# A change to a kernel

A Trainium2 kernel in raw Bass. Each change is traced through the code before it is run; then its result is given, and at the end why.

## The inputs

From the reference program:

~~~python
D_MODEL = 1024
BATCH = 1
SEQ = 512
DEPTH = 1
CHUNK = 64
N_META = 16
PAD = CHUNK - N_META
A_KDIM = 128
A_HEADS = D_MODEL // A_KDIM
A_FDIM = A_HEADS * A_KDIM
A_WIDTH = D_MODEL // 2
A_VDIM = A_WIDTH // A_HEADS
POOL_WINDOWS = (2, 4, 8, 16)
B_GROUPS = 4
B_WIDTH = D_MODEL // 2
B_GDIM = B_WIDTH // B_GROUPS
N_BRANCH = 2
SPLITS = (A_FDIM, 2 * A_FDIM, 2 * A_FDIM + A_WIDTH, 2 * A_FDIM + 2 * A_WIDTH,
          2 * A_FDIM + 2 * A_WIDTH + B_WIDTH, 2 * A_FDIM + 2 * A_WIDTH + B_WIDTH + D_MODEL)
IN_COLS = 2 * A_FDIM + 2 * A_WIDTH + B_WIDTH + N_BRANCH * D_MODEL
D_FF = ((8 * D_MODEL // 3 + 127) // 128) * 128
CONV_W = 3
EPS = 1e-6
DEPTH_2 = 2
HEAD_DIM = 64
N_Q_HEADS = 12
N_KV_HEADS_A = 4
N_MEM_HEADS = 4
N_MEM = 256
MIX_WIDTH = (N_Q_HEADS + N_MEM_HEADS) * HEAD_DIM
W_IN_A = (N_Q_HEADS + 2 * N_KV_HEADS_A + N_MEM_HEADS) * HEAD_DIM
W_IN_B = (3 * N_Q_HEADS + N_MEM_HEADS) * HEAD_DIM
WINDOW = 128
BLOCK = 128
GRID_W = 64
NA_ROWS_MAX = 8
NA_COLS = 16
def setup_inputs(seed=0):
    out = dict(first_inputs(seed))
    for name, value in second_inputs(seed + 1).items():
        if name != "x":
            out[name + "_2"] = value
    return out
def setup_inputs(seed=0):
    import zlib
    import numpy as np
    out = dict(_drawn_inputs(seed))
    spreads = {}
    factors = {'b_f': 8.0,
     'head_norm_g': 2.733,
     'conv_b': 8.0,
     'norm_mix_2': 6.479,
     'norm_ffn_2': 2.726,
     'norm_mem_2': 8.0,
     'norm_final_2': 2.875,
     'sink_a_2': 4.831}
    for name, (base, spread) in spreads.items():
        noise = np.random.default_rng([zlib.crc32(name.encode()), seed]).standard_normal(out[name].shape)
        drawn = base * np.exp(spread * noise) if base else spread * noise
        out[name] = __import__('jax').numpy.asarray(drawn.astype(out[name].dtype))
    for name, factor in factors.items():
        out[name] = (out[name] * factor).astype(out[name].dtype)
    return out
~~~

## The kernel

This version passes the check below. Parts that the changes do not touch are left out, as marked.

~~~python
from contextlib import ExitStack
import concourse.bass as bass
from concourse import mybir
from concourse.alu_op_type import AluOpType as ALU
ACT = mybir.ActivationFunctionType
AX = mybir.AxisListType
F32 = mybir.dt.float32
F32R = mybir.dt.float32r
U8 = mybir.dt.uint8
P = 128
D = 1024
KD = D // P
SEQ = 512
META = 16
T1 = META + SEQ
HALF = T1 // 2
EPS = 1e-6
HEADS = D // P
VD = 64
WIDTH = D // 2
LEVELS = 7
CHUNKS = SEQ // P
PADC = 16
# ... lines 24 to 27 left out
HD = 64
QH = 12
KVA = 4
MH = 4
AH = QH + MH
NMEM = 256
GRID_R, GRID_C = 8, 64
BC = GRID_C // 4
NEG = -1e30
SLOT = FH * P
UNIT = KD * P
def columns():
    at, n = {}, 0
    for name, width in (("lb0", 8), ("lb1", 8), ("norm1", 8), ("b_f", 8), ("head_g", 4), ("pool_scale", 4),
                        ("norm2", 8), ("conv_w", 3 * FT), ("conv_b", FT), ("final_g", 8), ("mix_g", 16),
                        ("ffn_g", 16), ("mem_g", 8), ("out_g", 8), ("sink", QH)):
        at[name] = n
# ... lines 45 to 48 left out
    at, n = {}, 0
    for name, width in (("ident", P), ("ones", P), ("pair_ones", P), ("restart", T1), ("first_counts", 64),
                        ("eps", 1), ("slopes", QH)):
        at[name] = n
# ... lines 53 to 55 left out
def build(nc, t):
    pc, cc = columns(), constant_columns()
    ctx = ExitStack()
    with ctx:
        def sem(name):
            return ctx.enter_context(nc.semaphore(name))
        fixed = [(nc.sbuf_usable_end - nc.sbuf_bytes_remaining + 31) // 32 * 32]
        def sb(at, name, shape, dt=F32):
            size = 1 if dt == U8 else 4
            for n in shape[1:]:
                size *= n
            x = nc.alloc_sbuf_tensor_at(name, shape, dt, offset=at[0])
            at[0] += (size + 31) // 32 * 32
            return x
        par = sb(fixed, "par", [P, pc["all"]])
        con = sb(fixed, "con", [P, cc["all"]])
        masks = sb(fixed, "masks", [P, LEVELS, P], U8)
# ... lines 73 to 78 stand in the diff
        w_lo = [sb(fixed, f"w_lo{i}", [P, SLOT], F32R) for i in range(2)]
        H = sb(fixed, "H", [P, KD, T1])
        z_hi = sb(fixed, "z_hi", [P, KD, T1], F32R)
        z_lo = sb(fixed, "z_lo", [P, KD, T1], F32R)
        region = fixed[0]
        at = [region]
        x_rows = sb(at, "x_rows", [P, CHUNKS, D])
        meta_rows = sb(at, "meta_rows", [META, D])
        at = [region]
        qf = sb(at, "qf", [P, 2 * HEADS, T1])
        gates = sb(at, "gates", [P, 2 * KD, T1])
        og = sb(at, "og", [P, 4, T1])
        pin = sb(at, "pin", [P, 4, PADC + T1])
        V = sb(at, "V", [P, CHUNKS, WIDTH])
        V0 = sb(at, "V0", [META, WIDTH])
        scratch = at[0]
        at = [scratch]
        sq = [sb(at, f"sq{i}", [P, T1]) for i in range(2)]
        acc = sb(at, "acc", [P, T1])
        rstd = sb(at, "rstd", [P, T1])
        sig = sb(at, "sig", [P, T1])
        z_now = [sq[0], sq[1], rstd, sig]
        row_scale = rstd
        mask_rows = nc.alloc_sbuf_tensor_at("mask_rows", [P, LEVELS * P], F32, offset=at[0])
        pool_a = sb(at, "pool_a", [P, PADC + T1])
        pool_b = sb(at, "pool_b", [P, PADC + T1])
        at = [scratch + 5 * 4 * T1]
# ... lines 106 to 112 stand in the diff
        g_hi = sb(at, "g_hi", [P, FH, T1], F32R)
        g_lo = sb(at, "g_lo", [P, FH, T1], F32R)
# ... lines 115 to 126 left out
        at = [scratch + 5 * 4 * T1]
# ... lines 128 to 136 left out
        at = [region]
# ... lines 138 to 141 left out
        at[0] = max(at[0], memory_end)
        bias = [sb(at, "bias0", [P, GRID_R * (48 + 32 + 32)])]
        rpb_raw = [sb(at, f"rpb_raw{i}", [P, GRID_R, 48]) for i in range(2)] + [rpb_last]
        assert at[0] <= scratch
        at = [fixed[0] - 2 * 4 * KD * T1]
        ls = [sb(at, f"ls{i}", [P, 4, 3 * P]) for i in range(3)]
        bias += [sb(at, f"bias{i}", [P, GRID_R * (48 + 32 + 32)]) for i in range(1, 3)]
        pts = [sb(at, f"pts{i}", [P, 3 * P]) for i in range(2)]
# ... lines 150 to 155 stand in the diff
        A = sb(at, "A", [P, T1])
        qe = sb(at, "qe", [P, SEQ])
# ... lines 158 to 163 stand in the diff
        dec = sb(at, "dec", [P, 4])
        vh = sb(at, "vh", [P, CHUNKS, VD])
# ... lines 166 to 171 stand in the diff
        def two(x):
            return x.rearrange("p (b n) -> p b n", b=2)
# ... lines 174 to 180 left out
        def halves(x, l):
            h = 2 ** l
            lo = 0 if l <= 3 else META
            v = x[:, lo:T1].rearrange("p (n s h) -> p n s h", s=2, h=h)
            return v[:, :, 0, :], v[:, :, 1, :], v[:, :, 0, h - 1:h].to_broadcast([P, (T1 - lo) // (2 * h), h])
        def right_halves(x, l):
            return x.rearrange("p (n s h) -> p n s h", s=2, h=2 ** l)[:, :, 1, :]
        def chunked(x, n):
            return x.rearrange("p (c t) -> p c t", c=n)
        x_loaded, const_loaded, late_loaded = [sem("x_loaded0"), sem("x_loaded1")], sem("const_loaded"), sem("late")
        w_loaded = [sem("w_loaded0"), sem("w_loaded1")]
        hi_done = sem("hi_done")
        lo_done = sem("lo_done")
        used = sem("used")
        ps_free = [sem(f"ps_free{i}") for i in range(2)]
# ... lines 196 to 198 left out
        def stage(prefix, *names):
            return {n: sem(f"{prefix}_{n}") for n in names}
        qs = stage("qf", "sig")
# ... lines 202 to 208 stand in the diff
        class Round:
            def __init__(self, sems, base):
# ... lines 211 to 252 left out
        for l in range(2):
            STREAM += [(f"qk{l}", (10, 14)[l], UNIT), (f"v{l}", (2, 8)[l], (UNIT, 2 * 384)[l]),
                       (f"out{l}", 8, UNIT)]
            for half in "ab":
                STREAM += [(f"up{l}_{half}", 2 * FH, UNIT), (f"down{l}_{half}", 8, SLOT)]
        UNITS, WIDTHS = {}, []
        for name, count, width in STREAM:
# ... lines 260 to 266 stand in the diff
                              [(f"qk{l}", (5, 7)[l], (5, 7)[l]), (f"out{l}", 4, 4)]
                              + [(f"{w}{l}_{h}", c, c) for h in "ab" for w, c in (("up", FH), ("down", 4))]]):
            FREED[name] = so_far
            so_far = (so_far[0] + a, so_far[1] + b)
        POOL_HEADS, NORM_HEADS = (0, 1, 2, 4), (3, 5, 7)
        def x_of(h, l):
            return X[(LEVELS * h + l) % 3]
# ... lines 274 to 324 left out
        def cols(w, c0, kt=KD, k0=0, width=P):
            return w[k0 * P:(k0 + kt) * P, bass.ds(c0, width)].rearrange("(k p) c -> p k c", p=P)
        def turn_of(level):
            return level + 1 if level <= 3 else level + 3
        @block.sync
        def _(sp):
# ... lines 331 to 359 left out
            for name, w in (("branch", w_branch), ("out", t["w_out"][0])):
                with sp.Fori(0, 4) as i:
                    n = UNITS[name] + 2 * i
                    load(n, 0, cols(w, i * (2 * P)))
# ... lines 364 to 370 stand in the diff
                    with sp.Fori(0, FH) as j:
                        n = UNITS[f"up{tag}_{half}"] + 2 * j
# ... lines 373 to 393 left out
            for l in range(2):
# ... lines 395 to 406 left out
                n, kt, width = UNITS[f"v{l}"], (4, 2)[l], (KVA * HD, 384)[l]
# ... lines 408 to 425 left out
        def _(pool):
# ... lines 427 to 441 left out
            for g, w in enumerate(WINDOWS):
# ... lines 443 to 455 left out
                pool.tensor_scalar(src[:, PADC + 16:], src[:, PADC + 16:], 1.0 / w, 1.0, ALU.mult, ALU.mult)\
                    .then_inc(pools["step"], 1)
                steps += 2
                pool.wait_ge(pools["step"], steps)
                pool.tensor_tensor(pin[:, g, PADC:], src[:, PADC:], pin[:, g, PADC:], ALU.subtract)\
# ... lines 461 to 480 stand in the diff
                head(h)
            def low(src, hi, lo, done):
                pool.tensor_tensor(lo, src, hi.bitcast(F32), ALU.subtract).then_inc(done, 1)
            for p in range(3):
                pool.wait_ge(oas["hi"], p + 5)
# ... lines 486 to 532 left out
        def _(act):
            def split_hi(n, s, width=UNIT):
                act.wait_ge(w_loaded[s], (n - s) * 8 + 16)
                act.wait_ge(used, n + 1)
                act.activation(w_hi[s][:, 0:width], raw[s][:, 0:width], ACT.Copy).then_inc(hi_done, 1)
# ... lines 538 to 572 left out
            def qf_step(h):
# ... lines 574 to 578 left out
                act.activation(two(qf[:, 2 * h + 1, :]), out528(1), ACT.Sigmoid, bias=vec("b_f", h))\
                   .then_inc(ps_free[1], 1)
            with act.Fori(0, HEADS) as h:
                qf_step(h)
            def logarithms(h):
# ... lines 584 to 599 stand in the diff
                for s in range(2):
# ... lines 601 to 623 stand in the diff
                act.activation(qe[:, :], A[:, META:], ACT.Exp).then_inc(mx["qe_exp"], 1)
                act.activation(dec[:, 0:3], A[:, META + P - 1:META + 3 * P:P], ACT.Exp).then_inc(mx["qe_exp"], 1)
                if h and h % 2 == 0:
# ... lines 627 to 635 stand in the diff
                    act.activation(two(pin[:, g, PADC:]), out528(0), ACT.Identity, scale=vec("pool_scale", g))\
# ... lines 637 to 649 stand in the diff
                    split_hi(n + 2 * h + 3, 1)
            def taken(p):
                act.wait_ge(mx["o"], 2 * p + 3)
                act.activation(qf[:, 4 * p, META:], ps[3][:, 0, :], ACT.Copy).then_inc(mx["o_read"], 1)
                act.activation(qf[:, 4 * p, 0:META], ps[3][:, 1, 96:96 + META], ACT.Copy).then_inc(mx["o_read"], 1)
# ... lines 655 to 657 left out
            def inverse(p, i):
                act.wait_ge(oas["sum"], p + 1)
                act.activation(two(qf[:, 4 * p + 2, :]), out528(i), ACT.Ln, scale=1.0 / VD, bias=eps)\
                   .then_inc(pools["free"], 1)
                act.wait_ge(pools["free"], (4, 6, 7, 8)[p])
                act.activation(qf[:, 4 * p + 2, :], qf[:, 4 * p + 2, :], ACT.Exp, scale=-0.5).then_inc(oas["inv"], 1)
# ... lines 664 to 681 stand in the diff
                    act.activation(gates[:, m, :], gates[:, m, :], ACT.Sigmoid).then_inc(brs["sig"], 1)
                    act.activation(gates[:, HEADS + m, :], gates[:, HEADS + m, :], ACT.Sigmoid)\
                       .then_inc(brs["sig"], 1)
                    split_hi(n + m + 2, s)
                    act.wait_ge(brs["mixed"], m + 3)
                    act.activation(mix_hi[:, m, :], zt[s][:, :], ACT.Copy).then_inc(brs["hi"], 1)
            def residual_squares(name, tokens, sems, g=None, g2=None, order=None):
                n, freed = UNITS[name], FREED[name]
                def one(m, s, width):
                    if sems:
                        act.wait_ge(ps_free[s], freed[s] + 2 + m // 2)
                        hi, x, square = z_hi[:, m, 0:tokens], h_tile(tokens, m), sq[s][:, 0:tokens]
# ... lines 694 to 696 left out
                                act.wait_ge(*sems.at("z_lo", m - 1))
                            act.activation(blocked(z), x, ACT.Identity, scale=g(m)).then_inc(sems["z"], 1)
                            act.wait_ge(*sems.at("z", m + 1))
                            act.activation(hi, z, ACT.Copy).then_inc(sems["z_hi"], 1)
                        elif g:
                            act.activation(hi, x, ACT.Identity, scale=g(m)).then_inc(sems["z_hi"], 1)
# ... lines 703 to 791 left out
            def layer(l):
# ... lines 793 to 837 left out
                def exps(h, r, memory, blocks):
                    for b in blocks:
                        lo, width = span(memory, b)
                        act.activation(ls[r][:, b, lo:lo + width], ls[r][:, b, lo:lo + width], ACT.Exp,
                                       bias=neg_max[r][:, b:b + 1], accum_out=row_sum[r][:, b:b + 1])\
                           .then_inc(s["exp"], 1)
                def copy(h, memory, b):
                    _, width = span(memory, b)
# ... lines 846 to 848 left out
                def step(h, r, n_, g):
                    mid, back = 1 <= n_ <= AH, 2 <= n_ < AH + 2
# ... lines 851 to 853 left out
                    if mid:
                        act.wait_ge(*s.at("neg", h))
                        if l == 0 and not memory:
                            act.activation(sink_exp[(r + 2) % 3][:, :], neg_max[(r + 2) % 3][:, :], ACT.Exp,
                                           bias=vec("sink", h - 1))
# ... lines 859 to 885 left out
        def _(dve):
            def split_lo(n, s, width=UNIT):
                dve.wait_ge(hi_done, n + 1)
                dve.tensor_tensor(w_lo[s][:, 0:width], raw[s][:, 0:width], w_hi[s][:, 0:width].bitcast(F32),
                                  ALU.subtract).then_inc(lo_done, 1)
            dve.wait_ge(const_loaded, 32)
# ... lines 892 to 897 stand in the diff
            dve.tensor_tensor(lbc[:, 1, :], lb1, lbc[:, 2, :], ALU.subtract).then_inc(lb_step, 1)
            dve.wait_ge(lb_step, 4)
            dve.tensor_tensor(lbc[:, 0, :], lbc[:, 2, :], lbc[:, 3, :], ALU.add).then_inc(lb_step, 1)
# ... lines 901 to 970 left out
            with dve.Fori(0, HEADS) as h:
                split_lo(n + 2 * h + 2, 0)
                dve.wait_ge(qs["sig"], h + 1)
                dve.tensor_tensor(two(qf[:, 2 * h, :]), out528(0), two(sig[:, :]), ALU.mult).then_inc(ps_free[0], 1)
                split_lo(n + 2 * h + 3, 1)
            def scan(h):
                dve.wait_ge(mx["ln"], h + 1)
# ... lines 978 to 1023 stand in the diff
                    dve.wait_ge(mx["exp"], h * LEVELS + l + 1)
                    dve.tensor_tensor(right, right, qright, ALU.mult).then_inc(mx["mul_r"], 1)
                def take(h, l):
                    tt = turn_of(l)
# ... lines 1028 to 1032 left out
                    dve.copy_predicated(taken, mask.to_broadcast([P, 4, P // (2 * w), w]),
                                        ps[2][:, tt % 2, 0:SEQ // 2].rearrange("p (c n h) -> p c n h", c=4, h=w))\
                       .then_inc(mx["score_read"], 1)
                s0 = ps[3][0:META, 1, :]
                def take_meta(l):
# ... lines 1038 to 1055 stand in the diff
                    split_lo(n + 2 * h + 1, 1)
                dve.wait_ge(mx["qe_exp"], 2 * h + 1)
                dve.tensor_tensor(qe[:, :], qe[:, :], qf[:, 2 * h, META:], ALU.mult).then_inc(mx["qe"], 1)
                dve.wait_ge(mx["o"], h + 1)
                dve.wait_ge(mx["turn"], 10 * h + 2)
                dve.tensor_tensor(chunked(sc[:, :], 4), chunked(ps[2][:, 0, :], 4),
# ... lines 1062 to 1067 stand in the diff
                sub(h, 4)
                mul_right(3)
                split_lo(n + 2 * h + 2, 0)
                take(h, 2)
                sub(h, 5)
# ... lines 1073 to 1078 stand in the diff
                sub(h, 6)
                take_meta(1)
# ... lines 1081 to 1086 left out
                for c in range(1, 4):
                    dve.wait_ge(mx["states"], 3 * h + c)
                    x = dve.scalar_tensor_tensor(st[:, c, :], st[:, c - 1, :], dec[:, c - 1:c],
                                                 ps[2][:, 0, c * VD:(c + 1) * VD], ALU.mult, ALU.add)
                    x.then_inc(mx["states"] if c < 3 else mx["score_read"], 1)
                take(h, 4)
                mul_right(6)
# ... lines 1094 to 1101 stand in the diff
                else:
                    take(h, 5)
                    take(h, 6)
            def scaled_pair(p):
                tile = qf[:, 4 * p, :]
                dve.wait_ge(oas["inv"], p + 1)
                dve.scalar_tensor_tensor(tile, tile, vec("head_g", p), qf[:, 4 * p + 2, :],
                                         ALU.mult, ALU.mult).then_inc(oas["scaled"], 1)
                dve.wait_ge(oas["scaled"], p + 1)
# ... lines 1111 to 1120 stand in the diff
            dve.tensor_tensor(z_lo[:, 3, :], qf[:, 12, :], z_hi[:, 3, :].bitcast(F32), ALU.subtract)\
               .then_inc(oas["last_lo"], 1)
            n = UNITS["branch"]
            with dve.Fori(0, 4) as i:
# ... lines 1125 to 1136 left out
            def residual(name, tokens, sems, g=None, twice=False, order_in=None, order_out=None):
# ... lines 1138 to 1142 left out
                def add(m, s, i):
# ... lines 1144 to 1155 left out
                if sems:
                    for m in range(8):
                        s = m % 2
                        add(m, s, m // 2)
                        if g:
                            lo, hi = z_lo[:, m, 0:tokens], z_hi[:, m, 0:tokens].bitcast(F32)
                            dve.wait_ge(ps_free[s], freed[s] + 2 + m // 2)
                            dve.wait_ge(*sems.at("z_hi", m + 1))
                            if order_out:
                                dve.tensor_tensor(lo, (ur, vr)[s][:, 0:tokens], hi, ALU.subtract)\
                                   .then_inc(sems["z_lo"], 1)
                            else:
                                dve.scalar_tensor_tensor(lo, h_tile(tokens, m), g(m), hi, ALU.mult, ALU.subtract)\
                                   .then_inc(sems["z_lo"], 1)
# ... lines 1170 to 1288 left out
            def layer(l):
# ... lines 1290 to 1352 left out
                def copy(h, memory, b):
                    _, width = span(memory, b)
# ... lines 1355 to 1426 left out
                                         ALU.mult, ALU.mult).then_inc(norm_o["z"], 1)
        @block.tensor
# ... lines 1429 to 1439 stand in the diff
            def gemm(name, tokens, count, hi, lo, kt=KD, tile_ready=None, outs_of=None, after_unit=None, in_unit=None):
                n, freed = UNITS[name], FREED[name]
# ... lines 1442 to 1458 stand in the diff
                if tile_ready:
                    pair(0, tile_ready)
                    with pe.Fori(0, count - 1) as i:
# ... lines 1462 to 1499 left out
            norm_sum(n1, T1)
            norm_spread(n1, T1)
# ... lines 1502 to 1530 stand in the diff
                    if i == 0 and h:
                        pe.wait_ge(pools["free"], min(h, 6 if h < 8 else 7))
                    pe.wait_ge(lo_done, n + 2 * h + i + 3)
# ... lines 1534 to 1537 left out
            def scores(h, tt, x, l=None):
# ... lines 1539 to 1542 left out
                bank = ps[2][:, tt % 2, :]
# ... lines 1544 to 1546 left out
                for c in range(CHUNKS):
                    lo = META + c * P
                    if x is None:
                        out, queries = bank[:, c * P:(c + 1) * P], rhs[:, lo:lo + P]
                    else:
                        out = bank[:, c * P // 2:(c + 1) * P // 2].rearrange("p (n h) -> p n h", h=2 ** l)
                        queries = right_halves(rhs[:, lo:lo + P], l)
# ... lines 1554 to 1565 stand in the diff
                    x = pe.transpose(ps[2][:, 1, c * P:(c + 1) * P], kd[:, META + (c - 1) * P:META + c * P], ident)
                x.then_inc(mx["turn"], 1)
# ... lines 1568 to 1576 left out
            def outputs(h):
                pe.wait_ge(mx["meta"], 5 * h + 5)
                pe.wait_ge(mx["score_read"], 9 * h + 11)
                pe.wait_ge(mx["qe"], h + 1)
                rows = slice(h % 2 * VD, (h % 2 + 1) * VD)
                pe.matmul(ps[3][rows, 1, 96:96 + META], vh0[:, :], sc0[:, :], start=True, stop=True)
                for c in range(CHUNKS):
                    cs = slice(c * P, (c + 1) * P)
                    pe.matmul(ps[3][rows, 0, cs], vh[:, c, :], sc[:, cs], start=True, stop=False)
                    x = pe.matmul(ps[3][rows, 0, cs], st[:, c, :], qe[:, cs], start=False, stop=True)
                x.then_inc(mx["o"], 1)
# ... lines 1588 to 1628 left out
                gate(h, 1, 6)
                level(h, 5)
# ... lines 1631 to 1637 stand in the diff
                    pe.wait_ge(lo_done, n + m + 3)
                    pe.wait_ge(brs["mixed"], m + 1)
                    for k in (4, 5, 6, 7, 0, 1, 2, 3):
                        x = branch_tile(s, m, k)
                    x.then_inc(used, 1)
            def mixed_tile(k):
                pe.wait_ge(oas["lo"], k + 1)
# ... lines 1645 to 1655 stand in the diff
            pair_sum(3, 2)
            mixed_tile(1)
            mixed_tile(2)
            pe.wait_ge(lo_done, n + 4)
# ... lines 1660 to 1672 stand in the diff
            gemm("out", T1, 4, mix_hi, mix_lo, KD, lambda k: pe.wait_ge(brs["lo"], k + 3))
# ... lines 1674 to 1726 left out
            def layer(l):
# ... lines 1728 to 1733 left out
                count, kt, width = ((2, 4, KVA * HD), (4, 2, 384))[l]
# ... lines 1735 to 1756 left out
                def scores(h, r, n_, b, kv):
                    memory = n_ >= QH
                    _, width = span(memory, b)
                    q = q_heads[:, n_, b * P:(b + 1) * P]
                    if memory:
                        keys = mk[:, MH * l + n_ - QH, :]
# ... lines 1763 to 1912 left out
~~~

## The check

Each version is built for the chip and then run in the instruction-level simulator with its race detector on. The run must end, and the outputs must be finite and agree with the reference within bounds. A version can fail by a data race, a semaphore race, a deadlock, NaN or inf, wrong values, a read of memory that it has not written, or a refusal by the build. The simulator fills memory that was never written with NaN and refuses most reads of bytes that still belong to an earlier tile.

## Change 1, to the kernel above

~~~diff
--- before.py
+++ after.py
@@ -73,6 +73,7 @@
         lbc = sb(fixed, "lbc", [P, 5, KD])
         stat = sb(fixed, "stat", [P, 13, 6])
         carrier = sb(fixed, "carrier", [P, 1])
+        tiny = sb(fixed, "tiny", [P, 1])
         minus = sb(fixed, "minus", [P, 4])
         raw = [sb(fixed, f"raw{i}", [P, SLOT]) for i in range(2)]
         w_hi = [sb(fixed, f"w_hi{i}", [P, SLOT], F32R) for i in range(2)]
@@ -106,7 +107,7 @@
         zt = [sb(at, f"zt{i}", [P, T1]) for i in range(2)]
         ta = sb(at, "ta", [P, T1])
         tb = sb(at, "tb", [P, T1])
-        at = [region]
+        at = [region + 2 * HEADS * 4 * T1]
         mix_hi = sb(at, "mix_hi", [P, KD, T1], F32R)
         mix_lo = sb(at, "mix_lo", [P, KD, T1], F32R)
         at = [region]
@@ -150,6 +151,8 @@
         assert at[0] <= fixed[0]
         at = [region]
         out_rows = sb(at, "out_rows", [P, CHUNKS, D])
+        pin_hi, pin_lo = ([sb([region + slot * 4 * T1], f"pin_{kind}{g}", [P, T1], F32R) for g, slot in enumerate(slots)]
+                          for kind, slots in (("hi", (1, 3, 6, 11)), ("lo", (2, 5, 7, 15))))
         at = [scratch]
         lf = sb(at, "lf", [P, T1])
         kk = sb(at, "kk", [P, T1])
@@ -158,6 +161,7 @@
         kd = sb(at, "kd", [P, META + 3 * P])
         X = [sb(at, f"X{i}", [P, T1]) for i in range(3)]
         kdt = sb(at, "kdt", [P, 4, P])
+        og_sigma = [sb([at[0] - 4 * SEQ + i * 4 * T1], f"og_sigma{i}", [P, T1]) for i in range(2)]
         sc = sb(at, "sc", [P, SEQ])
         sc0 = sb(at, "sc0", [META, META])
         st = sb(at, "st", [P, 4, VD])
@@ -166,6 +170,7 @@
         vh0 = sb(at, "vh0", [META, VD])
         spare = sb(at, "spare", [P, 1])
         pool_w = sb(at, "pool_w", [P, 4, P])
+        B = sb(at, "B", [P, T1])
         ps = [ctx.enter_context(nc.psum_tensor(f"ps{i}", [P, 2, 512], F32)) for i in range(4)]
         def out528(i):
             return ps[i][:, :, 0:HALF]
@@ -202,7 +207,7 @@
         og_sig = sem("og_sig")
         vs = stage("v", "act", "dve")
         pools = stage("pool", "step", "ready", "sum", "free")
-        mx = stage("mx", "ln", "scan", "sub", "exp", "mul_r", "mul_l", "k", "kd_sub", "kd_exp", "kd", "qe_exp",
+        mx = stage("mx", "ln", "scan", "sub", "exp", "mul_r", "mul_l", "k", "kd_sub", "kd_exp", "log_k", "less", "qe_exp",
                    "qe", "turn", "score_read", "kdt", "meta", "states", "vh", "o", "o_read")
         oas = stage("oa", "sq", "inv", "scaled", "z", "hi", "lo", "last_lo", "pin_lo", "sum")
         brs = stage("br", "sig", "a", "mixed", "hi", "lo")
@@ -260,7 +265,7 @@
             UNITS[name] = len(WIDTHS)
             WIDTHS += [width] * count
         FREED, so_far = {}, (0, 0)
-        for name, a, b in ([("qf", 8, 8), ("v", 1, 0), ("pinog", 4, 4), ("gates", 8, 8),
+        for name, a, b in ([("qf", 8, 8), ("v", 0, 1), ("pinog", 4, 4), ("gates", 8, 8),
                             ("out", 4, 4)] + [(f"{w}_{h}", c, c) for h in "ab" for w, c in (("up", FH), ("down", 4))]
                            + [("mem", 4, 2)]
                            + [x for l in range(2) for x in
@@ -364,7 +369,8 @@
                     load(n + 1, 1, cols(w, i * (2 * P) + P))
             def ffn(tag, w_up, w_down):
                 for b, half in enumerate("ab"):
-                    if tag == "" and b == 0:
+                    if tag == "" and b == 1:
+                        sp.wait_ge(used, UNITS["up_a"] + 2)
                         sp.dma_start(mem_rows[:, :, :], t["mem_2"][0].rearrange("(c p) d -> p c d", p=P))\
                           .then_inc(mem_loaded, 16)
                         sp.dma_start(att_con[:, :], t["attention_constants"]).then_inc(att_loaded, 16)
@@ -461,20 +467,9 @@
                     .then_inc(pools["ready"], 1)
                 pool.wait_ge(pools["ready"], g + 1)
             def head(h):
-                pool.wait_ge(mx["k"], h + 1)
-                for l in range(LEVELS):
-                    left, _, _ = halves(x_of(h, l)[:, :], l)
-                    kleft, _, _ = halves(kk[:, :], l)
-                    pool.wait_ge(mx["exp"], h * LEVELS + l + 1)
-                    pool.tensor_tensor(left, left, kleft, ALU.mult).then_inc(mx["mul_l"], 1)
-                    if l == 1:
-                        pool.wait_ge(mx["kd_exp"], h + 1)
-                        pool.tensor_tensor(kd[:, :], kd[:, :], kk[:, 0:META + 3 * P], ALU.mult)\
-                            .then_inc(mx["kd"], 1)
-                    if l == 2:
-                        pool.wait_ge(mx["o"], h + 1)
-                        pool.tensor_copy(vh[:, :, :], V[:, :, h * VD:(h + 1) * VD]).then_inc(mx["vh"], 1)
-                        pool.tensor_copy(vh0[:, :], V0[:, h * VD:(h + 1) * VD]).then_inc(mx["vh"], 1)
+                pool.wait_ge(mx["o"], h + 1)
+                pool.tensor_copy(vh[:, :, :], V[:, :, h * VD:(h + 1) * VD]).then_inc(mx["vh"], 1)
+                pool.tensor_copy(vh0[:, :], V0[:, h * VD:(h + 1) * VD]).then_inc(mx["vh"], 1)
             pool.wait_ge(vs["act"], 1)
             pool.wait_ge(vs["dve"], 1)
             for h in range(HEADS):
@@ -584,16 +579,21 @@
                 act.wait_ge(mx["scan"], h + 1)
                 act.activation(lf[:, :], qf[:, 2 * h + 1, :], ACT.Ln, scale=lbc[:, 1, h:h + 1],
                                bias=lbc[:, 0, h:h + 1]).then_inc(mx["ln"], 1)
+            def log_keys(h):
+                act.wait_ge(mx["sub"], LEVELS * h)
+                act.wait_ge(mx["k"], h + 1)
+                act.activation(B[:, :], kk[:, :], ACT.Ln, bias=tiny[:, :]).then_inc(mx["log_k"], 1)
             n = UNITS["v"]
             split_hi(n + 2, 0)
             act.wait_ge(lb_step, 10)
             act.wait_ge(ps_free[1], FREED["v"][1] + 1)
             logarithms(0)
+            log_keys(0)
             split_hi(n + 3, 1)
             split_hi(n + 4, 0)
             act.wait_ge(used, n + 6)
-            act.activation(V[:, 0:2, :], ps[0][:, :, :], ACT.Copy).then_inc(ps_free[0], 1)
-            act.activation(V0[:, :], ps[2][0:META, 0, :], ACT.Copy).then_inc(vs["act"], 1)
+            act.activation(V0[:, :], ps[1][0:META, 0, :], ACT.Copy).then_inc(ps_free[1], 1)
+            act.activation(V[:, 0:2, :], ps[2][:, :, :], ACT.Copy).then_inc(vs["act"], 1)
             split_hi(n + 5, 1)
             n = UNITS["pinog"]
             with act.Fori(0, 2) as i:
@@ -601,23 +601,32 @@
                     split_hi(n + 2 * i + s + 2, s)
                     act.wait_ge(used, n + 2 * i + s + 3)
                     act.activation(two(pin[:, 2 * i + s, PADC:]), out528(s), ACT.Copy).then_inc(ps_free[s], 1)
-            with act.Fori(0, 2) as i:
-                for s in range(2):
-                    split_hi(n + 2 * i + s + 6, s)
-                    act.wait_ge(used, n + 2 * i + s + 7)
-                    act.activation(two((sig, rstd)[s][:, :]), out528(s), ACT.Sigmoid).then_inc(og_sig, 1)
+            def expo(h, l):
+                lo = 0 if l <= 3 else META
+                x = x_of(h, l)
+                act.wait_ge(mx["sub"], h * LEVELS + l + 1)
+                act.activation(x[:, lo:], x[:, lo:], ACT.Exp).then_inc(mx["exp"], 1)
+            def first_decays(h):
+                expo(h, 0)
+                expo(h, 1)
+                act.wait_ge(mx["kd_sub"], 2 * h + 2)
+                act.activation(kd[:, :], kd[:, :], ACT.Exp).then_inc(mx["kd_exp"], 1)
+                expo(h, 2)
+            for j in range(4):
+                s = j % 2
+                if j == 2:
+                    first_decays(0)
+                    split_hi(n + j + 6, s)
+                act.wait_ge(used, n + j + 7)
+                if j >= 2:
+                    act.wait_ge(ps_free[s], FREED["pinog"][s] + 4)
+                act.activation(two(og_sigma[s][:, :]), out528(s), ACT.Sigmoid).then_inc(og_sig, 1)
+                if j != 2:
+                    split_hi(n + j + 6, s)
             n = UNITS["gates"]
             def head(h):
-                def expo(l):
-                    lo = 0 if l <= 3 else META
-                    x = x_of(h, l)
-                    act.wait_ge(mx["sub"], h * LEVELS + l + 1)
-                    act.activation(x[:, lo:], x[:, lo:], ACT.Exp).then_inc(mx["exp"], 1)
-                expo(0)
-                expo(1)
-                act.wait_ge(mx["kd_sub"], 2 * h + 2)
-                act.activation(kd[:, :], kd[:, :], ACT.Exp).then_inc(mx["kd_exp"], 1)
-                expo(2)
+                if h:
+                    first_decays(h)
                 act.wait_ge(mx["o"], h + 1)
                 if h and h % 2 == 0:
                     taken(h // 2 - 1)
@@ -627,9 +636,9 @@
                     squared(h // 2 - 1)
                 act.wait_ge(used, n + 2 * h + 3)
                 act.activation(two(gates[:, h, :]), out528(0), ACT.Copy).then_inc(ps_free[0], 1)
-                expo(3)
+                expo(h, 3)
                 split_hi(n + 2 * h + 2, 0)
-                expo(4)
+                expo(h, 4)
                 if h in POOL_HEADS:
                     g = POOL_HEADS.index(h)
                     act.wait_ge(pools["sum"], g + 1)
@@ -637,13 +646,18 @@
                        .then_inc(pools["free"], 1)
                 elif h in NORM_HEADS:
                     inverse(NORM_HEADS.index(h), 0)
-                expo(5)
+                expo(h, 5)
+                if h >= 6:
+                    for g in (2 * h - 12, 2 * h - 11):
+                        act.activation(pin_hi[g][:, :], pin[:, g, PADC:], ACT.Copy).then_inc(oas["hi"], 1)
                 if h + 1 < HEADS:
                     logarithms(h + 1)
                 act.wait_ge(mx["turn"], 10 * h + 7)
                 act.activation(kdt[0:META, 0, :], ps[2][0:META, 1, 0:P], ACT.Copy).then_inc(mx["kdt"], 1)
                 act.activation(kdt[:, 1:, :], chunked(ps[2][:, 1, P:], 3), ACT.Copy).then_inc(mx["kdt"], 1)
-                expo(6)
+                expo(h, 6)
+                if h + 1 < HEADS:
+                    log_keys(h + 1)
                 act.wait_ge(used, n + 2 * h + 4)
                 act.activation(two(gates[:, HEADS + h, :]), out528(1), ACT.Copy).then_inc(ps_free[1], 1)
                 if h + 1 < HEADS:
@@ -664,18 +678,17 @@
             act.preload_act_table_set("natural_log_exp_and_others")
             for h in range(HEADS):
                 head(h)
-            for g in range(4):
-                act.activation(z_hi[:, 4 + g, :], pin[:, g, PADC:], ACT.Copy).then_inc(oas["hi"], 1)
+            for p in range(3):
+                act.wait_ge(oas["z"], p + 1)
+                act.activation(z_hi[:, p, :], qf[:, 4 * p, :], ACT.Copy).then_inc(oas["hi"], 1)
             split_hi(n + 17, 1)
             taken(3)
             squared(3)
-            for p in range(3):
-                act.wait_ge(oas["z"], p + 1)
-                act.activation(z_hi[:, p, :], qf[:, 4 * p, :], ACT.Copy).then_inc(oas["hi"], 1)
             inverse(3, 2)
             act.wait_ge(oas["z"], 4)
             act.activation(z_hi[:, 3, :], qf[:, 12, :], ACT.Copy).then_inc(oas["hi"], 1)
             n = UNITS["branch"]
+            act.preload_act_table_set("sigmoid_and_others")
             with act.Fori(0, 4) as i:
                 for s in range(2):
                     m = 2 * i + s
@@ -892,6 +905,7 @@
             lb0 = par[:, pc["lb0"]:pc["lb0"] + 8]
             lb1 = par[:, pc["lb1"]:pc["lb1"] + 8]
             dve.memset(minus[:, :], -1.0)
+            dve.memset(tiny[:, :], 1e-37)
             dve.tensor_tensor(lbc[:, 2, :], lb0, lb1, ALU.max).then_inc(lb_step, 1)
             dve.wait_ge(lb_step, 1)
             dve.tensor_tensor(lbc[:, 0, :], lb0, lbc[:, 2, :], ALU.subtract).then_inc(lb_step, 1)
@@ -978,46 +992,70 @@
                 dve.tensor_tensor_scan(A[:, :], restart, lf[:, :], 0.0, ALU.mult, ALU.add).then_inc(mx["scan"], 1)
             def keys(h):
                 if h:
-                    dve.wait_ge(mx["mul_l"], LEVELS * h)
+                    dve.wait_ge(mx["turn"], 10 * (h - 1) + 2)
+                    dve.wait_ge(mx["log_k"], h)
                 dve.tensor_scalar(kk[:, :], qf[:, 2 * h + 1, :], lbc[:, 2, h:h + 1], lbc[:, 1, h:h + 1],
                                   ALU.mult, ALU.add).then_inc(mx["k"], 1)
+            def less_decay(h):
+                dve.wait_ge(mx["scan"], h + 2)
+                dve.wait_ge(mx["log_k"], h + 1)
+                dve.tensor_tensor(B[:, :], B[:, :], A[:, :], ALU.subtract).then_inc(mx["less"], 1)
             dve.wait_ge(late_loaded, 32)
             dve.tensor_copy(masks[:, :, :].rearrange("p a b -> p (a b)"), mask_rows[:, :]).then_inc(masks_ready, 1)
             n = UNITS["v"]
             split_lo(n + 2, 0)
             split_lo(n + 3, 1)
+            keys(0)
             scan(0)
-            keys(0)
             split_lo(n + 4, 0)
             dve.wait_ge(used, n + 6)
-            dve.tensor_copy(V[:, 2:4, :], ps[1][:, :, :]).then_inc(vs["dve"], 1)
+            dve.tensor_copy(V[:, 2:4, :], ps[3][:, :, :]).then_inc(vs["dve"], 1)
             split_lo(n + 5, 1)
             n = UNITS["pinog"]
             with dve.Fori(0, 2) as i:
                 split_lo(n + 2 * i + 2, 0)
                 split_lo(n + 2 * i + 3, 1)
-            with dve.Fori(0, 2) as i:
-                for s in range(2):
-                    split_lo(n + 2 * i + s + 6, s)
-                    dve.wait_ge(og_sig, 2 * i + s + 1)
-                    dve.tensor_tensor(two(og[:, 2 * i + s, :]), out528(s), two((sig, rstd)[s][:, :]), ALU.mult)\
-                       .then_inc(ps_free[s], 1)
+            def sub(h, l):
+                x = x_of(h, l)
+                left, right, _ = halves(x[:, :], l)
+                _, aright, ref = halves(A[:, :], l)
+                bleft, _, _ = halves(B[:, :], l)
+                if l >= 3:
+                    dve.wait_ge(mx["turn"], 10 * h + turn_of(l - 3) + 2)
+                elif h:
+                    dve.wait_ge(mx["turn"], 10 * (h - 1) + turn_of(l + 4) + 2)
+                dve.tensor_tensor(right, aright, ref, ALU.subtract)
+                dve.tensor_tensor(left, ref, bleft, ALU.add).then_inc(mx["sub"], 1)
+            def key_decays():
+                dve.tensor_tensor(kd[:, 0:META], A[:, META - 1:META].to_broadcast([P, META]), B[:, 0:META],
+                                  ALU.add).then_inc(mx["kd_sub"], 1)
+                last = chunked(A[:, META:META + 3 * P], 3)[:, :, P - 1:P].to_broadcast([P, 3, P])
+                dve.tensor_tensor(chunked(kd[:, META:], 3), last, chunked(B[:, META:META + 3 * P], 3), ALU.add).then_inc(mx["kd_sub"], 1)
+            def gated(j):
+                s = j % 2
+                dve.wait_ge(og_sig, j + 1)
+                dve.tensor_tensor(two(og[:, j, :]), out528(s), two(og_sigma[s][:, :]), ALU.mult)\
+                   .then_inc(ps_free[s], 1)
+            gated(0)
+            split_lo(n + 6, 0)
+            gated(1)
+            split_lo(n + 7, 1)
+            dve.wait_ge(pools["ready"], 4)
+            less_decay(0)
+            dve.wait_ge(mx["less"], 1)
+            sub(0, 0)
+            sub(0, 1)
+            key_decays()
+            sub(0, 2)
+            split_lo(n + 8, 0)
+            gated(2)
+            gated(3)
+            split_lo(n + 9, 1)
             n = UNITS["gates"]
             dve.wait_ge(masks_ready, 1)
-            dve.wait_ge(pools["ready"], 4)
             dve.wait_ge(ps_free[0], FREED["gates"][0] + 1)
             dve.wait_ge(ps_free[1], FREED["gates"][1] + 1)
             def head(h):
-                def sub(h, l):
-                    x = x_of(h, l)
-                    left, right, _ = halves(x[:, :], l)
-                    aleft, aright, ref = halves(A[:, :], l)
-                    if l >= 3:
-                        dve.wait_ge(mx["turn"], 10 * h + turn_of(l - 3) + 2)
-                    elif h:
-                        dve.wait_ge(mx["turn"], 10 * (h - 1) + turn_of(l + 4) + 2)
-                    dve.tensor_tensor(right, aright, ref, ALU.subtract)
-                    dve.tensor_tensor(left, ref, aleft, ALU.subtract).then_inc(mx["sub"], 1)
                 def mul_right(l):
                     _, right, _ = halves(x_of(h, l)[:, :], l)
                     _, qright, _ = halves(qf[:, 2 * h, :], l)
@@ -1038,18 +1076,10 @@
                     dve.wait_ge(mx["meta"], 5 * h + l + 1)
                     dve.copy_predicated(sc0[:, :], masks[0:META, l, 0:META],
                                         s0[:, (l + 1) * META:(l + 2) * META]).then_inc(mx["meta"], 1)
-                if h == 0:
-                    dve.wait_ge(mx["scan"], 2)
-                    sub(0, 0)
-                    sub(0, 1)
-                dve.tensor_tensor(kd[:, 0:META], A[:, META - 1:META].to_broadcast([P, META]), A[:, 0:META],
-                                  ALU.subtract).then_inc(mx["kd_sub"], 1)
-                mid = chunked(A[:, META:META + 3 * P], 3)
-                dve.tensor_tensor(chunked(kd[:, META:], 3), mid[:, :, P - 1:P].to_broadcast([P, 3, P]), mid,
-                                  ALU.subtract).then_inc(mx["kd_sub"], 1)
                 if h:
+                    key_decays()
                     take(h - 1, 6)
-                sub(h, 2)
+                    sub(h, 2)
                 mul_right(0)
                 mul_right(1)
                 if h:
@@ -1062,6 +1092,8 @@
                                   ident.rearrange("p (c t) -> p c t", c=1).to_broadcast([P, 4, P]), ALU.mult)\
                    .then_inc(mx["score_read"], 1)
                 take(h, 0)
+                if h + 1 < HEADS:
+                    keys(h + 1)
                 sub(h, 3)
                 mul_right(2)
                 take(h, 1)
@@ -1073,6 +1105,11 @@
                 mul_right(4)
                 if h in NORM_HEADS:
                     scaled_pair(NORM_HEADS.index(h))
+                if h >= 6:
+                    for g in (2 * h - 12, 2 * h - 11):
+                        dve.wait_ge(oas["hi"], g + 1)
+                        dve.tensor_tensor(pin_lo[g][:, :], pin[:, g, PADC:], pin_hi[g][:, :].bitcast(F32),
+                                          ALU.subtract).then_inc(oas["pin_lo"], 1)
                 take(h, 3)
                 dve.tensor_tensor(sc0[:, :], s0[:, 0:META], ident[0:META, 0:META], ALU.mult).then_inc(mx["meta"], 1)
                 take_meta(0)
@@ -1094,8 +1131,8 @@
                 if h + 1 < HEADS:
                     dve.wait_ge(mx["sub"], (h + 1) * LEVELS)
                     scan(h + 1)
-                    keys(h + 1)
-                    dve.wait_ge(mx["scan"], h + 3)
+                    less_decay(h + 1)
+                    dve.wait_ge(mx["less"], h + 2)
                     sub(h + 1, 0)
                     take(h, 5)
                     sub(h + 1, 1)
@@ -1111,10 +1148,6 @@
                 dve.tensor_tensor(tile, tile, og[:, p, :], ALU.mult).then_inc(oas["z"], 1)
             for h in range(HEADS):
                 head(h)
-            for g in range(4):
-                dve.wait_ge(oas["hi"], g + 1)
-                dve.tensor_tensor(z_lo[:, 4 + g, :], pin[:, g, PADC:], z_hi[:, 4 + g, :].bitcast(F32), ALU.subtract)\
-                   .then_inc(oas["pin_lo"], 1)
             split_lo(n + 17, 1)
             scaled_pair(3)
             dve.wait_ge(oas["hi"], 8)
@@ -1429,11 +1462,17 @@
         def _(pe):
             uses = [0, 0]
             def products(s, k, w0, rhs_hi, rhs_lo, outs, first, last):
-                for w, rhs, a, b in ((w_hi, rhs_hi, first, False), (w_hi, rhs_lo, False, False),
-                                     (w_lo, rhs_hi, False, last)):
+                rounded(s, k, w0, rhs_hi, rhs_lo, outs, first)
+                return rest(s, k, w0, rhs_hi, outs, last)
+            def rounded(s, k, w0, rhs_hi, rhs_lo, outs, first):
+                for rhs, a in ((rhs_hi, first), (rhs_lo, False)):
                     for out, lo, width in outs:
-                        x = pe.matmul(out, w[s][:, w0 + k * P:w0 + (k + 1) * P], rhs[:, lo:lo + width],
-                                      start=a, stop=b)
+                        pe.matmul(out, w_hi[s][:, w0 + k * P:w0 + (k + 1) * P], rhs[:, lo:lo + width],
+                                  start=a, stop=False)
+            def rest(s, k, w0, rhs_hi, outs, last):
+                for out, lo, width in outs:
+                    x = pe.matmul(out, w_lo[s][:, w0 + k * P:w0 + (k + 1) * P], rhs_hi[:, lo:lo + width],
+                                  start=False, stop=last)
                 return x
             def outs528(i):
                 return [(ps[i][:, b, 0:HALF], b * HALF, HALF) for b in range(2)]
@@ -1442,17 +1481,25 @@
                 def pair(i, tile_ready):
                     for s in range(2):
                         pe.wait_ge(ps_free[s], freed[s] + 1 + i)
-                        pe.wait_ge(lo_done, n + 2 * i + s + 3)
                         if outs_of:
                             outs = outs_of(s)
                         else:
                             outs = outs528(s) if tokens == T1 else [(ps[s][:, 0, 0:tokens], 0, tokens)]
-                        for k in range(kt):
-                            if tile_ready and s == 0:
-                                tile_ready(k)
-                            x = products(s, k, 0, hi[:, k, :], lo[:, k, :], outs, k == 0, k == kt - 1)
-                            if in_unit and tile_ready and s == 1 and k == 3:
-                                in_unit()
+                        if tile_ready:
+                            pe.wait_ge(lo_done, n + 2 * i + s + 3)
+                            for k in range(kt):
+                                if s == 0:
+                                    tile_ready(k)
+                                x = products(s, k, 0, hi[:, k, :], lo[:, k, :], outs, k == 0, k == kt - 1)
+                                if in_unit and s == 1 and k == 3:
+                                    in_unit()
+                        else:
+                            pe.wait_ge(hi_done, n + 2 * i + s + 1)
+                            for k in range(kt):
+                                rounded(s, k, 0, hi[:, k, :], lo[:, k, :], outs, k == 0)
+                            pe.wait_ge(lo_done, n + 2 * i + s + 3)
+                            for k in range(kt):
+                                x = rest(s, k, 0, hi[:, k, :], outs, k == kt - 1)
                         x.then_inc(used, 1)
                         if after_unit and tile_ready and s == 0:
                             after_unit()
@@ -1502,29 +1549,31 @@
             gemm("qf", T1, HEADS, z_hi, z_lo, KD, z_tile(n1))
             uses = [HEADS, HEADS]
             n = UNITS["v"]
-            pe.wait_ge(ps_free[0], uses[0] + 1)
-            pe.wait_ge(ps_free[1], uses[1] + 1)
-            into = [(ps[0], 0, META), (ps[0], 1, META + P), (ps[1], 0, META + 2 * P), (ps[1], 1, META + 3 * P),
-                    (ps[2], 0, 0)]
+            into = [(ps[2], 0, META), (ps[2], 1, META + P), (ps[3], 0, META + 2 * P), (ps[3], 1, META + 3 * P)]
             for i in range(4):
                 pe.wait_ge(lo_done, n + i + 3)
                 s = i % 2
-                for kk_ in range(2):
-                    k = 2 * i + kk_
-                    for zz, ww, a, b in ((z_hi, w_hi, k == 0, False), (z_lo, w_hi, False, False),
-                                         (z_hi, w_lo, False, k == KD - 1)):
-                        for buf, bank, lo in into:
-                            x = pe.matmul(buf[:, bank, :], zz[:, k, lo:lo + P], ww[s][:, kk_ * 512:(kk_ + 1) * 512],
-                                          start=a, stop=b)
-                x.then_inc(used, 1)
-            uses = [uses[0] + 1, uses[1]]
-            pe.wait_ge(vs["dve"], 1)
+                def value_products(into):
+                    for kk_ in range(2):
+                        k = 2 * i + kk_
+                        for zz, ww, a, b in ((z_hi, w_hi, k == 0, False), (z_lo, w_hi, False, False),
+                                             (z_hi, w_lo, False, k == KD - 1)):
+                            for buf, bank, lo in into:
+                                x = pe.matmul(buf[:, bank, :], zz[:, k, lo:lo + P],
+                                              ww[s][:, kk_ * 512:(kk_ + 1) * 512], start=a, stop=b)
+                    return x
+                value_products(into)
+                if i == 0:
+                    pe.wait_ge(ps_free[1], uses[1] + 1)
+                value_products([(ps[1], 0, 0)]).then_inc(used, 1)
+            uses = [uses[0], uses[1] + 1]
             gemm("pinog", T1, 4, z_hi, z_lo)
             uses = [uses[0] + 4, uses[1] + 4]
             n = UNITS["gates"]
             base = list(uses)
             pe.wait_ge(late_loaded, 32)
             pe.wait_ge(vs["act"], 1)
+            pe.wait_ge(vs["dve"], 1)
             def gate(h, i, k):
                 if k == 0:
                     pe.wait_ge(ps_free[i], base[i] + 1 + h)
@@ -1554,12 +1603,12 @@
                     x_ = pe.matmul(out, lhs[:, lo:lo + P], queries, start=True, stop=True)
                 x_.then_inc(mx["turn"], 1)
             def level(h, l):
-                pe.wait_ge(mx["score_read"], 9 * h + (2, 3, 4, 5, 8, 8, 9)[l])
+                pe.wait_ge(mx["score_read"], 9 * h + (2, 3, 4, 5, 6, 8, 9)[l])
                 pe.wait_ge(mx["mul_r"], h * LEVELS + l + 1)
-                pe.wait_ge(mx["mul_l"], h * LEVELS + l + 1)
+                pe.wait_ge(mx["exp"], h * LEVELS + l + 1)
                 scores(h, turn_of(l), x_of(h, l), l)
             def decayed_keys(h):
-                pe.wait_ge(mx["kd"], h + 1)
+                pe.wait_ge(mx["kd_exp"], h + 1)
                 pe.wait_ge(mx["score_read"], 9 * h + 6)
                 pe.transpose(ps[2][0:META, 1, 0:P], kd[:, 0:META], ident)
                 for c in range(1, 4):
@@ -1631,7 +1680,8 @@
             level(HEADS - 1, 6)
             n = UNITS["branch"]
             def branch_tile(s, m, k):
-                return products(s, k, 0, z_hi[:, k, :], z_lo[:, k, :], outs528(2 * s + k // 4), k % 4 == 0, k % 4 == 3)
+                hi, lo = (z_hi[:, k, :], z_lo[:, k, :]) if k < 4 else (pin_hi[k - 4][:, :], pin_lo[k - 4][:, :])
+                return products(s, k, 0, hi, lo, outs528(2 * s + k // 4), k % 4 == 0, k % 4 == 3)
             def branch_pair(i):
                 for s in range(2):
                     m = 2 * i + s
@@ -1645,11 +1695,12 @@
                 return branch_tile(0, 0, k)
             pe.wait_ge(lo_done, n + 3)
             pe.wait_ge(ps_free[1], FREED["out"][1] + 1)
-            for k in range(4, 8):
-                pe.wait_ge(oas["pin_lo"], k - 3)
-                branch_tile(0, 0, k)
-                if k == 4:
-                    outputs(HEADS - 1)
+            pe.wait_ge(oas["pin_lo"], 4)
+            branch_tile(0, 0, 4)
+            branch_tile(0, 0, 5)
+            outputs(HEADS - 1)
+            branch_tile(0, 0, 6)
+            branch_tile(0, 0, 7)
             pe.wait_ge(ps_free[0], FREED["out"][0] + 1)
             pe.wait_ge(pools["free"], 7)
             mixed_tile(0)
@@ -1660,13 +1711,12 @@
             pe.wait_ge(mx["o_read"], 9)
             for k in (4, 5, 6, 7):
                 branch_tile(1, 1, k)
-            pe.wait_ge(pools["free"], 8)
-            branch_tile(1, 1, 0)
-            branch_tile(1, 1, 1)
             pe.wait_ge(oas["last_lo"], 1)
             branch_tile(0, 0, 3).then_inc(used, 1)
-            branch_tile(1, 1, 2)
-            branch_tile(1, 1, 3).then_inc(used, 1)
+            pe.wait_ge(pools["free"], 8)
+            for k in range(4):
+                x = branch_tile(1, 1, k)
+            x.then_inc(used, 1)
             with pe.Fori(0, 3) as i:
                 branch_pair(i + 1)
             pe.wait_ge(brs["mixed"], 9)
~~~

### Trace

1. Hunks in order.
- `tiny` [P,1] is added to the fixed tiles.
- `mix_hi`/`mix_lo` move onto the bytes of `gates`.
- `pin_hi`/`pin_lo` alias slots of `qf`; `og_sigma` aliases `kdt`/`sc`/`sc0`/`st`; `B` is appended to the scratch tiles.
- Stage `mx` loses `kd` and gains `log_k`, `less`. The tuple for `v` in the loop that fills `FREED` becomes (0, 1).
- The `mem_rows` DMA moves to half b with a wait on `used`.
- Pool `head` keeps only the `vh` copies.
- ACT gains `log_keys`, `first_decays`, `og_sigma` sigmoids and `pin_hi` copies; the V copies change banks.
- DVE gains `less_decay` and `key_decays`; `keys`, `sub`, `gated` and `pin_lo` are rewritten or moved.
- PE splits `products` into `rounded`/`rest`, puts V in `ps[2]`, `ps[3]`, `ps[1]`, and changes the level waits and branch order.

2. Space, in bytes.
- Fixed: par 832, con 3968, masks 896, lbc 160, stat 320, carrier, tiny and minus 96, six weight slots 33792, H and z 50688. This makes 90752.
- Region, through `V0`: 67584 + 8448 + 8704 + 8192 + 2048 = 94976, so `scratch` is 185728.
- Scratch tiles: lf, kk and A 6336, qe 2048, kd 1600, X 6336, kdt 2048, sc 2048, sc0 64, st 1024, dec 32, vh 1024, vh0 256, spare 32, pool_w 2048, B 2112. This makes 27008.
- The end is 212736 (with SLOT = 11·128), against 208 KiB = 212992. It fits by 256 bytes if the base is 0; the base itself is not printed. The Trainium skill's SBUF page gives 208 KiB only as approximate, so this stays a small risk.

3. Aliases in `qf`. `pin_hi` takes slots 1, 3, 6, 11 and `pin_lo` takes 2, 5, 7, 15. At h=6, g=0 and 1 are written; at h=7, g=2 and 3. Slot 6 is last read by `scaled_pair(1)` in DVE head 5. Slot 15 (the gate of head 7) is read by `logarithms(7)` and `keys(7)` in head 6, and `scan(7)` waits for `ln` 8. These orders hold.

4. `mix_hi` on `gates`. Tile m is written after `act.wait_ge(brs["mixed"], m + 3)`, and only slot m is replaced. The consumer of gates[m] lies in omitted lines, but `mixed` is raised after that product. The `mem_rows` DMA waits for `used` at `UNITS["up_a"] + 2`. `split_hi` of unit n waits `used` at n+1 for unit n-2, so `used` starts two ahead, and the wait means every `out` unit is done.

5. PSUM for V. PE waits `ps_free[1]` at uses[1]+1 = 9 before writing `ps[1]`; eight qf releases plus the starting one give 9. The V0 copy adds the tenth, matching `FREED["pinog"]` = (8, 9). Before the gates phase rewrites `ps[2]`/`ps[3]`, PE waits for both `vs["act"]` and `vs["dve"]`. No conflict here.

6. `keys(0)` now precedes `scan(0)`. Is `qf[:,1,:]` written by then? DVE has passed `split_lo(n + 2, 0)`, which waits for ACT's `split_hi(n + 2, 0)`, queued after every `qf_step`. The memory page calls the ScalarE queue strict FIFO, so the data is there. The question that remains is whether `keys(0)` is reached at all.

7. ACT at the start of the V phase, with n = UNITS["v"], issues in order:
- `split_hi(n + 2, 0)`, bringing `hi_done` to n+3;
- the waits on `lb_step` and `ps_free[1]`;
- `logarithms(0)`;
- `log_keys(0)`, whose waits are `act.wait_ge(mx["sub"], LEVELS * h)` = 0 and `act.wait_ge(mx["k"], h + 1)` = 1;
- `split_hi(n + 3, 1)`, which would bring `hi_done` to n+4.

So `hi_done` cannot reach n+4 until `mx["k"]` is 1.

8. DVE in the same phase:
- `split_lo(n + 2, 0)` waits `hi_done` ≥ n+3, met;
- `split_lo(n + 3, 1)` waits `dve.wait_ge(hi_done, n + 1)` with argument n+3, hence n+4;
- `keys(0)` follows, and carries the printed `.then_inc(mx["k"], 1)`;
- `scan(0)` follows that.

So `mx["k"]` cannot reach 1 until `hi_done` is n+4. ACT waits for DVE and DVE waits for ACT.

9. Could an offset break the cycle? `hi_done` counts one per `split_hi`, and `split_lo` reads `w_hi` of unit n after n+1, so a head start would let it read before the write. The new `pe.wait_ge(hi_done, n + 2 * i + s + 1)` uses the same count. For `mx["k"]`, the earlier pool `head` waited for h+1 before using kk of head h, which fits a count from 0. Other semaphores do start ahead (`scan` is awaited at h+2), and the lines that raise them are omitted; nothing printed raises `k` early. Before the change ACT went from `logarithms(0)` straight to `split_hi(n + 3, 1)`, so no cycle existed.

10. Can another engine help? PE in `v` waits `lo_done` for i=0, then for i=1 needs n+4, which is unit n+1, already split. It finishes units n and n+1, then needs unit n+2 and finally unit n+3, whose low part DVE holds. PE raises neither `k` nor `hi_done`. Pool waits for `vs["act"]`, or for pin data that ACT has not produced. The cycle stays closed.

11. Later places, briefly.
- Level 4 now waits `score_read` 6 instead of 8. It reuses bank 1 after the `kdt` copies, and the PE wait for those lies in omitted lines.
- `og_sigma` reuse at j=2 waits `ps_free[0]` ≥ 12 = 1+8+2+1, which `gated(0)` supplies.
- `sub` and `key_decays` read `B` after the waits on `mx["less"]`.
- `rounded` reads the low operand before `lo_done`. The readiness lambdas of the down products are omitted.

None of these is reached before the V phase.

12. Weighing. The mutual wait between `log_keys(0)` and `split_lo(n + 3, 1)` lies on every schedule, since both queues take their waits in order. It comes before any new alias is used. The tight space sum is the only earlier obstacle, and it fits on the printed numbers. The forecast is a hang in the V phase; the remaining doubt is an unseen initial raise of `mx["k"]`.

Verdict before the run: it deadlocks (chance of passing: 8 in 100).

### Result

The version deadlocked.

~~~text
DeadlockException: Deadlock detected!
simulate(): machine quiescent with 47 timeline(s) still parked — deadlock:
  core 0 I-1029: parked on SemWait { wait: SyncWait { sync_type: semaphore, id: 109, ant_name: Some("ps_free0"), wait_mode: sem_ge_imm, wait_value: Some(10), wait_reg: None }, receive_overhead_ns: 8 }
  core 0 I-13562: parked on SemWait { wait: SyncWait { sync_type: semaphore, id: 107, ant_name: Some("lo_done"), wait_mode: sem_ge_reg, wait_value: None, wait_reg: Some("SP_tmp_225") }, receive_overhead_ns: 0 }
  core 0 I-1454: parked on SemWait { wait: SyncWait { sync_type: semaphore, id: 130, ant_name: Some("mx_k"), wait_mode: sem_ge_imm, wait_value: Some(1), wait_reg: None }, receive_overhead_ns: 8 }
  core 0 I-3701: parked on SemWait { wait: SyncWait { sync_type: semaphore, id: 106, ant_name: Some("hi_done"), wait_mode: sem_ge_imm, wait_value: Some(20), wait_reg: None }, receive_overhead_ns: 7 }
[cut]
~~~

## Trying a fix

Steps 7 and 8 found it: `mx_k` 1 is `log_keys(0)`, and `hi_done` 20 is `split_lo(n + 3, 1)`, with `UNITS["v"]` = 16. The added `log_keys(0)` must follow `split_hi(n + 3, 1)`, so neither queue needs the other first. The message is cut after four waits.

~~~diff
--- before.py
+++ after.py
@@ -589,6 +589,6 @@
             act.wait_ge(ps_free[1], FREED["v"][1] + 1)
             logarithms(0)
+            split_hi(n + 3, 1)
             log_keys(0)
-            split_hi(n + 3, 1)
             split_hi(n + 4, 0)
             act.wait_ge(used, n + 6)
~~~

`split_hi(n + 3, 1)` needs only finished units and brings `hi_done` to 20; DVE then runs `keys(0)`, which releases `log_keys(0)`. `split_hi(n + 4, 0)` follows, and `less_decay(0)` comes later on DVE, so no new cycle appears. No count or space total changes. Faults hidden behind this hang remain possible: the new aliases in `qf` and `gates`, the looser level 4 wait, and the early `rounded` reads rest partly on omitted lines. Chance of passing: 70 in 100.

The patched version passed the check.

The run confirms that the hang is gone and that no later fault stops the simulated check; the patched version was not run on a chip. The patch cures the fault. It keeps `log_keys(0)` and gives up only its place ahead of `split_hi(n + 3, 1)`. By the code, `keys(0)` moved ahead of `split_lo(n + 3, 1)` on DVE would also open the cycle.

## Why change 1 failed

The rule comes from the code: two engines stop for good when each waits for an increment that stands behind the other's wait in program order and nothing else supplies it. Before the change, ACT waited for no `mx["k"]` at this point, so its weight split came first. The Trainium skill's page on debugging hangs lists unsatisfiable semaphore waits as a cause, so a chip would hang too (not run).

The trace in hindsight. The forecast was right. Steps 7 and 8 decided it. One sentence is false: step 11 ends "None of these is reached before the V phase", but `gemm("qf", ...)` comes before it, and its pairs after the first, which likely run without `tile_ready` (the loop body is not printed), already call `rounded` before `lo_done`. The forecast does not rest on it. Recounted: the sums 90752, 94976, 27008 and 212736 hold, as do 9 for `ps[1]` and 12 for the `og_sigma` wait. Step 9 rested partly on left-out lines for a raised starting count of `mx["k"]`; the park at 1 settles that no such raise met the wait. Step 2's doubt over the base of the space sum is settled too, since the build gave a program that ran. The hang hid the level-4 wait and the down products of step 11; the patched version keeps them as changed and passed with them, though no run tested any of them alone.

To carry over. When a change adds a wait to an engine, list what that engine queues behind the wait and check that the increment it waits for does not itself stand behind a wait for one of those items, directly or through a third engine.
